# A change to a kernel

A Trainium2 kernel in raw Bass. Each change is traced through the code before it is run; then its result is given, and at the end why.

## The inputs

From the reference program:

~~~python
D_MODEL = 1024
BATCH = 1
SEQ = 1024
DEPTH = 1
DEC_BATCH = 8
DEC_SEQ = 1
PAST_LEN = 2048
PAGE_SIZE = 128
RW_HEADS = 8
RW_HEAD = 64
RW_WIDTH = RW_HEADS * RW_HEAD
DECAY_LORA = 64
AAA_LORA = 64
GATE_LORA = 128
RW_COLS = 3 * RW_WIDTH + DECAY_LORA + AAA_LORA + GATE_LORA
RW_GN_EPS = 1e-5 * RW_HEAD * RW_HEAD
DA_HEADS = 4
DA_QK = 64
DA_V = 2 * DA_QK
DA_QK_WIDTH = 2 * DA_HEADS * DA_QK
DA_V_WIDTH = DA_HEADS * DA_V
DA_COLS = 2 * DA_QK_WIDTH + DA_V_WIDTH
GATE_COLS = 2 * D_MODEL
IN_COLS = RW_COLS + DA_COLS + GATE_COLS
D_FF = 128 * ((8 * D_MODEL // 3 + 127) // 128)
ROPE_THETA = 10000.0
Q_BLOCK = 128
NORM_EPS = 1e-6
F32 = jnp.float32
kernel_name = "rwkv7_diffattn_macaron_hybrid_step"
~~~

The reference program's inputs, by name, type and shape:

~~~text
x_prompt: float32 [1, 1024, 1024]
x_sample: float32 [8, 1, 1024]
cache_k: float32 [1, 160, 128, 8, 64]
cache_v: float32 [1, 160, 128, 4, 128]
state_wkv: float32 [1, 8, 8, 64, 64]
state_shift: float32 [1, 8, 1792]
page_table: int32 [8, 16]
ffn1_norm: float32 [1, 1024]
ffn1_up: float32 [1, 1024, 5632]
ffn1_down: float32 [1, 2816, 1024]
mix_norm: float32 [1, 1024]
w_in: float32 [1, 1024, 5376]
gate_bias: float32 [1, 2048]
rw_mu: float32 [1, 1792]
rw_w0: float32 [1, 512]
rw_w2: float32 [1, 64, 512]
rw_a0: float32 [1, 512]
rw_a2: float32 [1, 64, 512]
rw_g2: float32 [1, 128, 512]
rw_k_k: float32 [1, 512]
rw_k_a: float32 [1, 512]
rw_r_k: float32 [1, 8, 64]
rw_ln_w: float32 [1, 512]
rw_ln_b: float32 [1, 512]
da_lq1: float32 [1, 64]
da_lk1: float32 [1, 64]
da_lq2: float32 [1, 64]
da_lk2: float32 [1, 64]
da_subln: float32 [1, 512]
w_proj_a: float32 [1, 512, 1024]
w_proj_b: float32 [1, 512, 1024]
w_out: float32 [1, 1024, 1024]
ffn2_norm: float32 [1, 1024]
ffn2_up: float32 [1, 1024, 5632]
ffn2_down: float32 [1, 2816, 1024]
final_norm: float32 [1024]
~~~

## The kernel

This version passes the check below. Parts that the changes do not touch are left out, as marked.

~~~python
import concourse.bass as bass
from concourse import mybir
from concourse.alu_op_type import AluOpType as ALU
from contextlib import ExitStack
import math
import numpy as np
F32 = mybir.dt.float32
F32R = mybir.dt.float32r
I32 = mybir.dt.int32
ACT = mybir.ActivationFunctionType
AX = mybir.AxisListType.X
ds = bass.ds
P = 128
D = 1024
KT = D // P
# ... lines 16 to 18 left out
NCH = 3
# ... lines 20 to 23 left out
RW_COLS = 3 * RW + 256
ZT = RW_COLS // P
HP = 4
QT0, VT0, GT0 = ZT, ZT + 2 * HP, ZT + 3 * HP
GT = 2 * KT
C = 128
NC = NP // C
# ... lines 31 to 39 left out
LEVELS = 5
# ... lines 41 to 59 left out
def shape_constants():
# ... lines 61 to 78 left out
    put("pair_st", ((s // 2 == t // 2) & (s < t)) * 1.0)
    for l in range(LEVELS):
        half = 2 << l
        put(f"level{l}", ((s // (2 * half) == t // (2 * half)) & (s // half % 2 == 0) & (t // half % 2 == 1)) * 1.0)
# ... lines 83 to 89 left out
UNITS = ZT + GT
# ... lines 91 to 93 left out
SIDE = sorted([(1, 3, "rows", 0, 0), (1, 4, "rows", 1, 0), (2, 1, "self", 0, 0), (15, 3, "z_rows", 0, 0)]
              + [(HALF_OF[4 * b], 6, "q", b, 0) for b in range(NS)]
              + [(u + part, 1 + 3 * j, ("w", "a", "kk", "back")[part], h, j)
                 for h, u in enumerate(PREP_AT) for part in range(4) for j in range(1 if part == 2 else 3)])
NSIDE = len(SIDE)
SIDE_AT = {}
for _i, _piece in enumerate(SIDE):
    SIDE_AT[_piece[2:]] = _i + 1
LINES = [
# ... lines 103 to 111 left out
    [("x_moved0", 9), ("kv_moved0", 8), ("probs_made", 64), ("ck_t1_moved", NC * LEVELS)],
    [("x_moved1", 9), ("kv_moved1", 8), ("w_moved", 32), ("y_root", 1)],
    [("x_high", 9), ("side_moved", NSIDE), ("o_moved", 32), ("ck_tok_moved", 24), ("ya_high", NCH)],
    [("x_squared", 9), ("lam_exp", 1), ("z_act", 2), ("s_exp", 2), ("osum_moved", NS), ("ck_r_moved", NC), ("yb_high", NCH)],
    [("rstd_moved", 3), ("kk_scaled", HP), ("o_sq", 1), ("ck_u_moved", 2 * NC), ("merge_high", KT)],
    [("kk_sq", HP), ("ck_y_out", NC), ("y_moved1", 4)], [("ck_lo_moved", NC), ("o_root", 1)],
    [("tok_clear", 1), ("par_moved", 2), ("lam_prod", 1), ("x_scaled", 9), ("rope_done", 8), ("z_place", ZT), ("neg_max", 64),
     ("ck_lt", NC), ("yb_full", NCH), ("merge_full", KT), ("y_moved0", 5)],
    [("x_low", 9), ("vsam_made", HP), ("z_last", ZT), ("w_ready", 32), ("ck_aka", NC), ("yb_split", NCH),
     ("merged", KT)],
    [("ksam_made", 1), ("s_self_prod", 1), ("s_max_part", 1), ("s_shifted", 2), ("s_sum_part", 1),
# ... lines 123 to 129 stand in the diff
     ("o_sums", 1), ("ck_dy", NC * LEVELS), ("wkv_trans", 1), ("y_parts", 4 * NCH), ("tok_summed", 1)],
    [("side_made", NSIDE), ("w_trans_lo", 32), ("ck_tok", 24)],
    [("w_trans_hi", 16), ("ck_t1", NC * LEVELS)],
    [("o_done", 32), ("ck_dx", NC * (LEVELS - 1)), ("merge_a", KT)],
    [("value_used", 32), ("ck_r", NC)], [("osum_trans", NS), ("ck_u", 16)],
    [("z_diff", ZT), ("ck_mask", NC * LEVELS)], [("b_made", HP), ("ck_at", NC)], [("kp_made", HP), ("ck_bt", NC)],
# ... lines 136 to 160 left out
    def at(self, name, n):
        return self[name], n + self.base.get(name, 0)
def build(nc, A):
    ctx = ExitStack()
    with ctx:
        ev = Events(nc, ctx)
# ... lines 167 to 169 left out
        def at(name, cols, offset=None, dt=F32):
            if offset is None:
                offset = place[0]
                place[0] = (place[0] + cols * 4 + 31) // 32 * 32
            return nc.alloc_sbuf_tensor_at(name, [P, cols], dt, offset=offset)
# ... lines 175 to 179 left out
        def tiles(name, first, n, dt=F32):
# ... lines 181 to 205 left out
        def K(name, n=None):
            width = n or dict(CONST_COLS)[name]
            first = CONST_AT[name]
            if first >= CONST_AT[LOOP_CONSTS]:
                first -= CONST_AT[LOOP_CONSTS]
                return masks[:, first:first + width]
            return const[:, first:first + width]
# ... lines 213 to 273 left out
        aka, akr, arb = [both_heads(C) for _ in range(3)]
        Xs, Ys, btm = [[both_heads(64) for _ in range(2)] for _ in range(3)]
        bts, kts = [[per_head(C) for _ in range(2)] for _ in range(2)]
        LT, LO, T1s, Rs, Us = [both_heads(64) for _ in range(5)]
        vtok, ktok, btok, Pinv = [per_head(C) for _ in range(4)]
# ... lines 279 to 306 left out
        PS = ctx.enter_context(nc.psum_tensor("ps", [P, 8, 512], F32))
# ... lines 308 to 311 left out
        def ps4(bank, first=0, n=64):
# ... lines 313 to 360 left out
        def over_heads(a):
            return a.unsqueeze(1).broadcast_to([a.shape[0], HP, a.shape[1]])
        def over_blocks(a):
            return a.unsqueeze(1).broadcast_to([a.shape[0], 2 * HP, a.shape[1]])
        def over_both(a):
            return a.unsqueeze(1).unsqueeze(1).broadcast_to([a.shape[0], 2, HP, a.shape[1]])
        def heads8(a):
            return a.rearrange("p x h n -> p (x h) n")
        halves = (slice(0, 64), slice(64, 128))
# ... lines 370 to 372 left out
        def settle(eng):
            if eng is nc.scalar:
                nc.scalar.activation(idle[:, 0:1], idle[:, 1:2], ACT.Copy)
            else:
                nc.gpsimd.tensor_tensor(idle[:, 2:3], idle[:, 1:2], idle[:, 1:2], ALU.add)
            eng.drain()
        STEPS = 8 * HP
        FILL_STEP = [s for s in range(HP, STEPS - 2) for _ in range(2 if s in (17, 19, 22, 25, 26, 28) else 1)]
        def level(c, l):
            return c * LEVELS + l + 1
        def by_head(bank):
# ... lines 384 to 391 stand in the diff
        DS_PS, Y_PS = ps4(3), ps4(4, 0, C)
        FIRST = 4 * HP
        def score_at(step, m):
            return m * 512 + step % 2 * 1024 if step < FIRST else m * 1024
        VIEW_SC = SC.rearrange("p (b g m) -> p b g m", b=NS, g=PAGES)
# ... lines 397 to 399 left out
        def _(sp):
# ... lines 401 to 437 left out
            for n in range(UNITS + 2):
                if n < UNITS:
                    m = Z_ORDER[n] if n < ZT else GT0 + n - ZT
# ... lines 441 to 494 left out
        def _(pool):
# ... lines 496 to 513 left out
            for h in range(HP):
                pool.wait_ge(*ev.at("rope_done", HP + h + 1))
                pool.dma_start(k_save[h], Kr[:, h, :]).then_inc(ev["k_saved"], 16)
                for half in range(2):
                    pool.wait_ge(*ev.at(f"kv_moved{half}", h + 1))
                    pool.dma_start(rows4("k_prompt", half, h), kst[half]).then_inc(ev[f"k_stored{half}"], 16)
            for half in range(2):
                pool.wait_ge(*ev.at(f"kv_moved{half}", 2 * HP))
                pool.dma_start(A["v_prompt"][0, 0, half * 512:half * 512 + 512].rearrange("(t p) h d -> p t (h d)", p=P),
                               Vtok[:, 4 * half:4 * half + 4, :]).then_inc(ev["v_stored"], 16)
# ... lines 524 to 526 left out
            def spill_z(n):
# ... lines 528 to 530 left out
                pool.wait_ge(*ev.at("z_mixed", n + 1))
# ... lines 532 to 535 left out
            for n in range(UNITS):
# ... lines 537 to 544 left out
                if n >= ZT:
                    pool.wait_ge(*ev.at(f"gate_made{s}", p - ZPAIRS + 1))
                    pool.dma_start(g_save[n - ZT], T[:, s, :]).then_inc(ev[f"gate_saved{s}"], 16)
                for h in range(HP):
                    if PREP_AT[h] + 4 == n:
                        pool.wait_ge(*ev.at("cum_made", 2 * h + 2))
                        pool.dma_start(cum_save[h], cum).then_inc(ev["prep_stored"], 16)
                        pool.wait_ge(*ev.at("kk_made", h + 1))
# ... lines 553 to 560 left out
                if n == 16:
                    pool.wait_ge(*ev.at("side_moved", SIDE_AT["z_rows", 0, 0]))
                    pool.dma_start(A["shift_prompt"][0].rearrange("b (m p) -> (b m) p", p=P), zrow[0:ZT, :])\
                        .then_inc(ev["z_rows_stored"], 16)
                    pool.dma_start(A["shift_sample"][0].rearrange("b (m p) -> (b m) p", p=P), zrow[ZT:9 * ZT, :])\
# ... lines 566 to 572 left out
            pool.wait_ge(*ev.at("z_stored0", 16 * ring_before(ZT)))
            pool.wait_ge(*ev.at("z_stored1", 16 * ring_before(ZT + 1)))
# ... lines 575 to 598 left out
            def mask(c, l):
                n = c * LEVELS + l
                if n >= 2:
                    pool.wait_ge(*ev.at("ck_t1", n - 1))
                nc.gpsimd.tensor_tensor(heads8(btm[n % 2]), heads8(LT), over_blocks(K(f"level{l}")), ALU.mult)\
                    .then_inc(ev["ck_mask"], 1)
            def first_masks(c):
                pool.wait_ge(*ev.at("ck_lt", c + 1))
                mask(c, 0)
# ... lines 608 to 615 stand in the diff
                pool.wait_ge(*ev.at(done, 16 * HP))
            pool.wait_ge(*ev.at("masks_loaded", 16))
            pool.wait_ge(*ev.at("w_trans_lo", STEPS - 1))
            pool.wait_ge(*ev.at("w_trans_hi", STEPS - 1 - 4 * HP))
            pool.wait_ge(*ev.at("value_used", 4 * NS))
# ... lines 621 to 644 left out
            pool.wait_ge(*ev.at("ya_split", NCH))
# ... lines 646 to 656 left out
            pool.wait_ge(*ev.at("yb_split", NCH))
# ... lines 658 to 666 left out
        def _(act):
            sc = nc.scalar
            def split(s, c):
                act.wait_ge(*ev.at(f"w_loaded{s}", (c + 1) * 32))
                act.wait_ge(*ev.at(f"unit_done{s}", c))
                sc.activation(whi[s], stg[s], ACT.Copy).then_inc(ev[f"w_high{s}"], 1)
# ... lines 673 to 676 left out
            for t in range(10):
                n = P if t < 8 else NS
                if t < 9:
                    for half in range(2):
                        act.wait_ge(*ev.at("x_trans", 2 * t + half + 1))
                        sc.activation(X[:, 4 * half:4 * half + 4, t * P:t * P + n],
                                      PS[:, 6 + half, 0:4 * n].rearrange("p (k n) -> p k n", k=4), ACT.Copy)\
                            .then_inc(ev[f"x_moved{half}"], 1)
                if t:
                    b = slice((t - 1) * P, (t - 1) * P + (P if t < 9 else NS))
                    act.wait_ge(*ev.at("x_scaled", t))
                    sc.activation(H[0][:, :, b], turned(t - 1), ACT.Copy).then_inc(ev["x_high"], 1)
# ... lines 689 to 700 left out
            for half in range(2):
                sc.activation(rstd[:, 512 * half:512 * half + 512], PS[:, 6 + half, :], ACT.Copy).then_inc(ev["rstd_moved"], 1)
            act.wait_ge(*ev.at("rstd_rows", 2))
            sc.activation(rstd[:, NP:NT], PS[:, 6, 0:NS], ACT.Copy).then_inc(ev["rstd_moved"], 1)
            def x_final(m, k, c):
                name, acc = NORMS[m]
                act.wait_ge(*ev.at(f"psum_free{k % 2}", c + 1))
                if m < 2:
                    sc.activation(H[0][:, k, :], X[:, k, :], ACT.Copy, scale=param(name, k)).then_inc(ev["h_high"], 1)
# ... lines 710 to 712 left out
                if m == 2:
                    sc.activation(X[:, k, :], X[:, k, :], ACT.Copy, scale=param(name, k)).then_inc(ev["y_scaled"], 1)
# ... lines 715 to 718 left out
            def ffn(first, pairs, m):
                for gi, (j0, n) in enumerate(GROUPS):
                    def up(i, head=False):
# ... lines 722 to 731 left out
                        sc.activation(flat(G[0][:, ds(i, 1), :]), T[:, 1, :], ACT.Copy).then_inc(ev["ff_high"], 1)
# ... lines 733 to 750 left out
            def move_rows(i):
                for half in range(2):
                    act.wait_ge(*ev.at("kv_trans", 2 * i + half + 1))
                    if i < HP:
                        if i:
                            act.wait_ge(*ev.at(f"k_stored{half}", 16 * i))
# ... lines 757 to 759 left out
                    sc.activation(dst, PS[:, 6 + half, :].rearrange("p (t n) -> p t n", t=4), ACT.Copy)\
                        .then_inc(ev[f"kv_moved{half}"], 1)
# ... lines 762 to 770 left out
            def side_move(i, k, kind, a, j):
                act.wait_ge(*ev.at("side_made", i + 1))
                src, third = PS[:, 6 + i % 2, :], slice(j * CH, (j + 1) * CH)
                if kind == "rows":
                    sc.activation(srows[0:NS, 512 * a:512 * a + 512], src[0:NS], ACT.Copy).then_inc(ev["side_moved"], 1)
                if kind == "q":
                    if a >= 2:
                        act.wait_ge(*ev.at("k_used1", 2 * (a - 1)))
                    sc.activation(qrow[a % 2], src, ACT.Copy).then_inc(ev["side_moved"], 1)
# ... lines 780 to 784 left out
                if kind == "z_rows":
                    act.wait_ge(*ev.at("z_stored0", 16 * ring_before(ZT)))
                    sc.activation(zrow[0:9 * ZT, :], src[0:9 * ZT, 0:P], ACT.Copy).then_inc(ev["side_moved"], 1)
# ... lines 788 to 798 left out
                if kind == "back":
                    now = slice(3 * j * P, 3 * j * P + 3 * P if j < 2 else NT)
                    sc.activation(fac[:, now], src[:, 0:now.stop - now.start], ACT.Copy).then_inc(ev["side_moved"], 1)
            def squares(h):
                if h:
                    act.wait_ge(*ev.at("prep_stored", 4 * 16 * h))
                act.wait_ge(*ev.at("z_mixed", 2 + h + 1))
                sc.activation(kkh, kf[:, h, :], ACT.Copy, scale=param("rw_k_k", h)).then_inc(ev["kk_scaled"], 1)
# ... lines 807 to 816 left out
            def factors(h):
                act.wait_ge(*ev.at("kk_made", h + 1))
# ... lines 819 to 823 left out
            for n in range(UNITS):
# ... lines 825 to 827 left out
                if n == 2:
                    act.wait_ge(*ev.at("z_mixed", 2))
# ... lines 830 to 847 left out
            sc.activation(wsam, wsam, ACT.Exp, scale=LOGDECAY).then_inc(ev["w_sample"], 1)
            sc.activation(span, span, ACT.Exp, scale=LOGDECAY).then_inc(ev["ck_span"], 1)
            def sample_exp():
                act.wait_ge(*ev.at("s_shifted", 2))
                sc.activation(SC, SC, ACT.Exp, scale=SCALE).then_inc(ev["s_exp"], 1)
                sc.activation(sexp, sself, ACT.Exp, scale=SCALE).then_inc(ev["s_exp"], 1)
            def probs(step):
# ... lines 855 to 859 left out
                for m in range(2):
                    act.wait_ge(*ev.at("neg_max", 2 * step + m + 1))
                    b = score_at(step, m)
                    sc.activation(pr[:, s, m, 0:n], PSf[:, b:b + n], ACT.Exp,
                                  bias=small[:, 16 + 4 * s + m:17 + 4 * s + m], scale=SCALE,
                                  accum_out=small[:, 18 + 4 * s + m:19 + 4 * s + m]).then_inc(ev["probs_made"], 1)
            def decays(c):
# ... lines 867 to 869 left out
                for h in range(HP):
                    last = sc.activation(Pb[:, h, :], CUMX[h][:, c, :], ACT.Exp, scale=LOGDECAY)
                last.then_inc(ev["ck_p"], 1)
                for h in range(HP):
                    last = sc.activation(Pinv[:, h, :], CUMX[h][:, c, 1:C + 1], ACT.Exp, scale=-LOGDECAY)
                last.then_inc(ev["ck_p"], 1)
            probs(0)
            for step in range(STEPS):
# ... lines 878 to 884 left out
                sc.activation(wT[s][:, 0:n], PSf[:, 4 * 512:4 * 512 + n], ACT.Copy).then_inc(ev["w_moved"], 1)
# ... lines 886 to 893 left out
                sc.activation(Q[:, step % HP, qi * P:(qi + 1) * P], PS[:, 6, 0:P], ACT.Copy)
                if step and step % HP == 0:
                    sc.activation(rmix[:, (qi - 1) * P:qi * P], PS[:, 6, P:2 * P], ACT.Copy, scale=1.0 / P).then_inc(ev["o_rows"], 1)
                if step == STEPS - 1:
                    sc.activation(rmix[0:96, qi * P:NP], PS[0:96, 6, P:2 * P], ACT.Copy, scale=1.0 / P)
# ... lines 899 to 901 left out
                for b in range(NS):
                    if FILL_STEP[4 * b + 3] == step:
                        act.wait_ge(*ev.at("value_used", 4 * b + 4))
                        sc.activation(osum, PS[:, 7, :], ACT.Copy).then_inc(ev["osum_moved"], 1)
            def move(c, k, dst):
                act.wait_ge(*ev.at("ck_tok", 3 * c + k + 1))
# ... lines 908 to 918 stand in the diff
            act.wait_ge(*ev.at("o_sums", 1))
            sc.activation(rmix[96:P, NP - P:NP], PS[96:P, 3, 0:P], ACT.Copy, scale=1.0 / P)
            sc.activation(rmix[:, NP:NT], PS[:, 3, P:P + NS], ACT.Copy, scale=1.0 / P).then_inc(ev["o_rows"], 1)
            for c in range(NC + 1):
                p = c - 1
                if c < NC:
                    t1_move(c, 0)
                if c:
                    act.wait_ge(*ev.at("ck_r", p + 1))
                    sc.activation(Rs, R_PS, ACT.Copy).then_inc(ev["ck_r_moved"], 1)
                    if c == NC:
                        act.wait_ge(*ev.at("y_sample_in", 1))
                        sc.activation(Bf[:, :, NP:NT], CUM[:, :, NP:NT], ACT.Square).then_inc(ev["y_sample_sq"], 1)
                    solution(p, 0)
                if c < NC:
                    t1_move(c, 1)
                    act.wait_ge(*ev.at("ck_lo", c + 1))
                    sc.activation(LO[halves[0]], LO_PS[halves[0]], ACT.Copy).then_inc(ev["ck_lo_moved"], 1)
                if c:
                    solution(p, 1)
                if c < NC:
                    t1_move(c, 2)
                if c:
                    act.wait_ge(*ev.at("ck_y", p + 1))
                    sc.activation(CUM[:, :, p * C:(p + 1) * C], Y_PS, ACT.Copy)
                    sc.activation(Bf[:, :, p * C:(p + 1) * C], Y_PS, ACT.Square).then_inc(ev["ck_y_out"], 1)
                if c < NC:
                    t1_move(c, 3)
                    move(c, 0, vtok)
# ... lines 948 to 956 left out
            for j in range(NCH):
                b = third_of(j)
                act.wait_ge(*ev.at("y_used", 2 * NCH + j + 1))
                sc.activation(YA[0][:, :, b], CUM[:, :, b], ACT.Copy).then_inc(ev["ya_high"], 1)
            act.wait_ge(*ev.at("wkv_stored", 16))
            for j in range(NCH):
                b = third_of(j)
                act.wait_ge(*ev.at("yb_full", j + 1))
                sc.activation(YB[0][:, :, b], ybonus[:, :, b], ACT.Copy).then_inc(ev["yb_high"], 1)
            split(0, AT_MERGE)
            def merge(i, end):
                for s in range(2):
# ... lines 969 to 971 left out
                    sc.activation(flat(M[0][:, ds(i * 2 + s, 1), :]), T[:, 0, :], ACT.Copy).then_inc(ev["merge_high"], 1)
# ... lines 973 to 980 left out
            for t in range(1, 9, 2):
# ... lines 982 to 985 left out
                sc.activation(yout[t % 4], PSf[:, b:b + 1024], ACT.Copy, scale=tok[:, t:t + 1]).then_inc(ev["y_moved1"], 1)
        @block.vector
        def _(dve):
            ev.prime(dve, "vector")
            v = nc.vector
            def in_turn(instruction):
                dve.drain()
# ... lines 993 to 999 left out
            in_turn(v.tensor_copy(zshift, PS[:, 5, P:P + NS * ZT].rearrange("p (b m) -> p b m", m=ZT)).then_inc(ev["par_moved"], 1))
# ... lines 1001 to 1018 left out
            in_turn(v.tensor_scalar(tok, tok, 1.0 / D, EPS, ALU.mult, ALU.add).then_inc(ev["tok_mean"], 1))
# ... lines 1020 to 1022 left out
            def x_final(m, k):
# ... lines 1024 to 1029 left out
                if k:
                    in_turn(v.tensor_tensor(acc, acc, T[:, k % 2, :], ALU.add).then_inc(ev["sq_added"], 1))
            def norm_end(m):
                acc = NORMS[m][1]
                dve.wait_ge(*ev.at("sq_summed", m + 1))
                in_turn(v.tensor_scalar(ch3(acc), dense[1], 1.0 / D, EPS, ALU.mult, ALU.add).then_inc(ev["mean_made"], 1))
# ... lines 1036 to 1080 left out
            def rope(dst, u):
# ... lines 1082 to 1087 left out
                in_turn(v.tensor_tensor(dst, dst, T[:, s, :], ALU.add).then_inc(ev["rope_done"], 1))
# ... lines 1089 to 1154 left out
            def unit_keys(h):
                dve.wait_ge(*ev.at("side_moved", SIDE_AT["back", h, 2]))
                in_turn(v.tensor_tensor(kkh, kkh, fac, ALU.mult).then_inc(ev["kk_made"], 1))
            q_diag(0)
            split(1, AT_Z)
            for n in range(UNITS):
# ... lines 1161 to 1186 left out
                if n < ZT:
                    dve.wait_ge(*ev.at("z_diff", n + 1))
                    in_turn(v.scalar_tensor_tensor(zm, zm, param("rw_mu", m), z, ALU.mult, ALU.add).then_inc(ev["z_mixed"], 1))
# ... lines 1190 to 1233 left out
            def maxima(step):
# ... lines 1235 to 1237 left out
                for a, k in ((0, 2),) if qi < 4 else ((0, 1), (1, 1)):
# ... lines 1239 to 1242 left out
                    in_turn(v.tensor_tensor(diag, diag, K("causal").unsqueeze(1).broadcast_to([P, k, P]), ALU.add))
# ... lines 1244 to 1247 left out
            def o_inverse(qi):
                b = slice(qi * P, (qi + 1) * P if qi < 7 else NT)
                dve.wait_ge(*ev.at("o_rows", qi + 1))
                in_turn(v.tensor_scalar(rmix[:, b], rmix[:, b], 0.0, EPS, ALU.max, ALU.add))
# ... lines 1252 to 1281 left out
            def wide(name):
                return K(name).unsqueeze(1).broadcast_to([P, 2 * HP, C])
            def blocks(c):
                x = heads8(Xs[c % 2])
                dve.wait_ge(*ev.at("ck_blocks", c + 1))
                if c:
                    dve.wait_ge(*ev.at("ck_mask", level(c - 1, LEVELS - 1)))
                in_turn(v.tensor_tensor(LT, ABA_PS, over_both(K("strict_neg")), ALU.mult).then_inc(ev["ck_lt"], 1))
# ... lines 1290 to 1307 stand in the diff
                in_turn(v.tensor_tensor(new, Ss[p % 2], DS_PS, ALU.add))
                in_turn(v.tensor_tensor(new, new, bc(span[:, :, p:p + 1], 64), ALU.mult).then_inc(ev["ck_s"], 1))
                if p + 1 < NC:
                    mean = mean8[:, 0:HP]
                    in_turn(v.tensor_reduce(mean, new, AX, ALU.add))
                    in_turn(v.scalar_tensor_tensor(Sc[(p + 1) % 2], mean.unsqueeze(2).broadcast_to([P, HP, 64]), -1.0 / 64, new,
                                                   ALU.mult, ALU.add).then_inc(ev["ck_sc"], 1))
            def centred_values(c):
                dve.wait_ge(*ev.at("ck_tok_moved", 3 * c + 1))
                in_turn(v.tensor_reduce(mean8, vtok.rearrange("p h (x n) -> p (h x) n", x=2), AX, ALU.add))
                mean = mean8.rearrange("p (h x) -> p h x", h=HP).unsqueeze(3).broadcast_to([P, HP, 2, 64])
                in_turn(v.tensor_scalar(mean8, mean8, 1.0 / 64, None, ALU.mult))
                in_turn(v.tensor_tensor(Bf[:, :, c * C:(c + 1) * C].rearrange("p h (x n) -> p h x n", x=2),
                                        vtok.rearrange("p h (x n) -> p h x n", x=2), mean, ALU.subtract).then_inc(ev["ck_vc"], 1))
            def centred_solution(p):
                dve.wait_ge(*ev.at("ck_u_moved", 2 * p + 2))
                in_turn(v.tensor_reduce(mean8, heads8(Us), AX, ALU.add))
                mean = mean8.rearrange("p (x h) -> p x h", x=2).unsqueeze(3).broadcast_to([P, 2, HP, 64])
                in_turn(v.tensor_scalar(mean8, mean8, 1.0 / 64, None, ALU.mult))
                in_turn(v.tensor_tensor(KKn[:, :, p * C:(p + 1) * C].rearrange("p h (x n) -> p x h n", x=2), Us, mean, ALU.subtract)
                        .then_inc(ev["ck_uc"], 1))
            def token_rows(p):
# ... lines 1330 to 1332 left out
                in_turn(v.tensor_scalar(Rf[:, 0, cols], PS[:, 7, 0:n], 0.0, GN_EPS, ALU.max, ALU.add))
# ... lines 1334 to 1336 left out
            def state_step(k):
# ... lines 1338 to 1344 left out
                if part == 1:
                    in_turn(v.tensor_reduce(sa, stm, AX, ALU.add))
# ... lines 1347 to 1355 left out
                if part == 6:
                    in_turn(v.tensor_tensor(S, S, stm, ALU.add).then_inc(ev["state_new"], 1))
                if part == 7:
                    in_turn(v.tensor_tensor(stm, S, row, ALU.mult).then_inc(ev["row_used"], 1))
                if part == 8:
                    in_turn(v.tensor_reduce(ysam[:, h, :], stm, AX, ALU.add).then_inc(ev["y_sample"], 1))
# ... lines 1362 to 1368 left out
            for c in range(NC + 1):
                p = c - 1
                if c < NC:
                    level_sums(c, 0)
                    dve.wait_ge(*ev.at("ck_aka_made", c + 1))
                    in_turn(v.tensor_tensor(heads8(aka), heads8(AKA_PS), wide("strict"), ALU.mult).then_inc(ev["ck_aka"], 1))
                else:
                    dve.wait_ge(*ev.at("y_sample_sum", 1))
                    in_turn(v.scalar_tensor_tensor(CUM[:, :, NP:NT], PS[:, 5, 0:HP * NS].rearrange("p (h b) -> p h b", h=HP), -1.0 / 64,
                                                   ysam, ALU.mult, ALU.add).then_inc(ev["y_sample_in"], 1))
# ... lines 1379 to 1391 left out
                if c < NC:
# ... lines 1393 to 1396 left out
                    in_turn(v.tensor_tensor(heads8(akr), heads8(AKR_PS), wide("incl"), ALU.mult).then_inc(ev["ck_akr"], 1))
                    level_sums(c, 4)
                    dve.wait_ge(*ev.at("ck_abr_made", c + 1))
                    in_turn(v.tensor_tensor(heads8(arb), heads8(ABR_PS), wide("incl"), ALU.mult).then_inc(ev["ck_arb"], 1))
# ... lines 1401 to 1406 left out
            def ya_low(j):
                b = third_of(j)
                dve.wait_ge(*ev.at("ya_high", j + 1))
                in_turn(v.tensor_tensor(YA[1][:, :, b], CUM[:, :, b], YA[0][:, :, b].bitcast(F32), ALU.subtract)
                        .then_inc(ev["ya_split"], 1))
# ... lines 1412 to 1426 left out
            for j in range(NCH):
# ... lines 1428 to 1430 left out
                in_turn(v.scalar_tensor_tensor(CUM[:, HP - 1, b], CUM[:, HP - 1, b], param("rw_ln_b", HP - 1), gate[:, HP - 1],
                                               ALU.add, ALU.mult).then_inc(ev["y_used"], 1))
                if j:
                    ya_low(j - 1)
            for j in range(NCH):
                b, scale = third_of(j), spread_at(3 * NCH + j)
# ... lines 1437 to 1446 left out
            def merge(i, end):
                for s in range(2):
# ... lines 1449 to 1454 left out
                    in_turn(v.tensor_tensor(ch3(T[:, 0, :]), ch3(ga), dense[0], ALU.mult).then_inc(ev["merge_a_free"], 1))
# ... lines 1456 to 1458 left out
                    in_turn(v.tensor_tensor(T[:, 0, :], T[:, 0, :], T[:, 1, :], ALU.add).then_inc(ev["merge_full"], 1))
# ... lines 1460 to 1463 left out
            for k in range(KT):
# ... lines 1465 to 1469 left out
                in_turn(v.tensor_tensor(ch3(X[:, k, :]), ch3(X[:, k, :]), dense[s], ALU.add).then_inc(ev[f"psum_free{s}"], 1))
# ... lines 1471 to 1473 left out
            in_turn(v.tensor_scalar(tok[:, 0:8], PS[:, 6, 0:8], 1.0 / D, EPS, ALU.mult, ALU.add).then_inc(ev["tok_mean"], 1))
# ... lines 1475 to 1488 left out
        def _(pe):
# ... lines 1490 to 1513 left out
            def norm_sum(m):
                pe.wait_ge(*ev.at("sq_added", (m + 1) * (KT - 1)))
                pe.wait_ge(*ev.at("psum_free1", (AT_QK, AT_FFN2)[m]))
                column_sums(1, K("ones"), NORMS[m][1]).then_inc(ev["sq_summed"], 1)
# ... lines 1518 to 1525 left out
            def turn_x(t):
                n = P if t < 8 else NS
                pe.wait_ge(*ev.at(f"x_loaded{t}", 16))
                for half in range(2):
                    if t:
                        pe.wait_ge(*ev.at(f"x_moved{half}", t))
# ... lines 1532 to 1597 left out
            def turn_rows(i):
# ... lines 1599 to 1602 left out
                for half in range(2):
                    if i:
                        pe.wait_ge(*ev.at(f"kv_moved{half}", i))
# ... lines 1606 to 1610 left out
            for u in range(3 * HP):
# ... lines 1612 to 1615 left out
                if u == 2:
                    pe.wait_ge(*ev.at("lam_prod", 1))
                    mm(PS[:, 7, 0:1], K("top_ones"), small[:, 2:3], start=True, stop=True)
                    mm(PS[:, 7, 1:2], K("bottom_ones"), small[:, 2:3], start=True, stop=True).then_inc(ev["lam_sums"], 1)
# ... lines 1620 to 1624 left out
            def side_piece(i, k, kind, a, j):
# ... lines 1626 to 1641 left out
                if kind == "z_rows":
                    pe.wait_ge(*ev.at("z_last", ZT))
# ... lines 1644 to 1674 left out
            def sample_sums():
                pe.wait_ge(*ev.at("s_sum_part", 1))
                pe.wait_ge(*ev.at("k_used1", 4 * NS // 2))
                mm(PS[:, 7, 0:64], K("ones"), smaxp, start=True, stop=True).then_inc(ev["s_sum"], 1)
# ... lines 1679 to 1715 left out
            for step in range(8 * HP):
# ... lines 1717 to 1725 left out
                for t in range(qi + 1):
                    last = nc.tensor.transpose(PS[:, 4 + t // 4, (t % 4) * P:(t % 4 + 1) * P],
                                               pr[:, s, 0, t * P:(t + 1) * P], K("ident"))
# ... lines 1729 to 1751 left out
            def blocks(c):
                art, bt = ar[c % 2], bts[c % 2]
# ... lines 1754 to 1757 left out
                for h in range(HP):
                    for x, t in SQUARES:
                        q, s = halves[x], halves[t]
                        mm(ABA_PS[s, x, h], bt[q, h, s], art[q, h, 0, s], start=True, stop=True)
                for h in range(HP):
                    for x, t in SQUARES:
                        q, s = halves[x], halves[t]
                        last = mm(L_PS[s, x, h], art[q, h, 0, s], bt[q, h, s], start=True, stop=True)
                last.then_inc(ev["ck_blocks"], 1)
            def lower_products(c, l):
                m, x = btm[(c * LEVELS + l) % 2], Xs[c % 2]
                pe.wait_ge(*ev.at("ck_mask", level(c, l)))
                if l == 0:
# ... lines 1771 to 1780 stand in the diff
                pe.wait_ge(*ev.at("ck_t1_moved", level(c, l)))
                if l == 0:
                    pe.wait_ge(*ev.at("ck_y_first", c + 1))
# ... lines 1784 to 1793 stand in the diff
                        for q in halves:
                            last = mm(DY_PS[q, a, h], T1s[q, a, h], y[q, a, h], start=True, stop=True)
                last.then_inc(ev["ck_dy"], 1)
            def grams(out, left, right, done):
                for h in range(HP):
                    for x, q in enumerate(halves):
                        last = mm(out[:, x, h], left[q, h, :], right[q, h, :], start=True, stop=True)
                last.then_inc(ev[done], 1)
            def turn(c, k, src):
                for h in range(HP):
                    last = nc.tensor.transpose(TOK_PS[k][:, h], src[:, h], K("ident"))
                last.then_inc(ev["ck_tok"], 1)
            def right_side(p):
                art, old = ar[p % 2], Ss[p % 2]
                pe.wait_ge(*ev.at("ck_tok_moved", 3 * p + 3))
# ... lines 1809 to 1825 stand in the diff
                if c < NC:
                    pe.wait_ge(*ev.at("ck_lo_moved", c + 1))
                for x, q in enumerate(halves):
                    for h in range(HP):
                        mm(DS_PS[q, h], ktok[:, h, q], vtok[:, h, q], start=True, stop=False)
                        last = mm(DS_PS[q, h], btok[:, h, q], Us[:, x, h], start=False, stop=True)
                last.then_inc(ev["ck_ds"], 1)
            def outputs(p):
                art, old = ar[p % 2], Sc[p % 2]
# ... lines 1835 to 1838 left out
                for h in range(HP):
                    for x, q in enumerate(halves):
                        mm(Y_PS[q, h], old[q, h, :], art[q, h, 1, :], start=(h == 0), stop=False)
                pe.wait_ge(*ev.at("ck_vc", p + 1))
                for h in range(HP):
                    for x, q in enumerate(halves):
                        mm(Y_PS[q, h], vc[:, h, q], akr[:, x, h], start=False, stop=False)
                pe.wait_ge(*ev.at("ck_uc", p + 1))
                for h in range(HP):
                    for x, q in enumerate(halves):
# ... lines 1849 to 1866 left out
            for h in range(HP):
                last = mm(PS[32 * h:32 * h + 1, 3, P:P + NS], K("ones")[:, 0:1], osq_sample[:, h, :], start=True, stop=True)
            last.then_inc(ev["o_sums"], 1)
            for c in range(NC + 1):
                p, run_level = c - 1, c < NC
                art, bt, kt = ar[c % 2], bts[c % 2], kts[c % 2]
# ... lines 1873 to 1876 left out
                if c == NC:
                    pe.wait_ge(*ev.at("y_sample", HP))
                    pe.wait_ge(*ev.at("ck_arb", NC))
                    mm(PS[:, 5, 0:HP * NS], K("block_ones"), flat(ysam), start=True, stop=True).then_inc(ev["y_sample_sum"], 1)
                if run_level:
                    level_products(c, 0)
                if c:
# ... lines 1884 to 1890 stand in the diff
                        pe.wait_ge(*ev.at("ck_arb", c))
                    else:
                        pe.wait_ge(*ev.at("ck_lt", 1))
                    grams(AKA_PS, kt, art[:, :, 0, :], "ck_aka_made")
                    lower_products(c, 1)
# ... lines 1896 to 1904 stand in the diff
                        pe.wait_ge(*ev.at("o_rows", 2 * HP))
                    for h in range(HP):
                        for x, q in enumerate(halves):
                            last = mm(LO_PS[halves[0], x, h], bt[q, h, halves[0]], art[q, h, 0, halves[1]], start=True, stop=True)
# ... lines 1909 to 1916 stand in the diff
                    state_change(p)
                if run_level:
                    level_products(c, 2)
                if c:
                    outputs(p)
# ... lines 1922 to 1937 left out
                else:
                    pe.wait_ge(*ev.at("ck_lo_moved", 1))
                grams(AKR_PS, kt, art[:, :, 1, :], "ck_akr_made")
# ... lines 1941 to 1947 left out
                grams(ABR_PS, bt, art[:, :, 1, :], "ck_abr_made")
                pe.wait_ge(*ev.at("ck_akr", c + 1))
                turn(c, 2, bt)
            pe.wait_ge(*ev.at("ck_s", NC + 1))
            for h in range(HP):
                last = nc.tensor.transpose(ps4(6, 0, P)[0:64, h], Ss[NC % 2][:, h], K("ident"))
            last.then_inc(ev["wkv_trans"], 1)
            pe.wait_ge(*ev.at("ck_rows_in", NC))
            for part in range(4 * NCH):
                kind, j = divmod(part, NCH)
# ... lines 1958 to 1960 left out
                if 2 <= part < 3 * NCH + 2:
                    pe.wait_ge(*ev.at("y_used", part - 1))
                if part == NCH:
# ... lines 1964 to 1982 left out
            pe.wait_ge(*ev.at("ya_split", NCH))
            pe.wait_ge(*ev.at("yb_full", 2))
            def merge(i, head=False):
                for s in range(2):
                    m = i * 2 + s
                    pe.wait_ge(*ev.at(f"w_split{s}", i + (AT_MERGE + 1)))
                    if not (head and s == 0):
                        pe.wait_ge(*ev.at("merge_a_free", m))
                    product(0, YA, HP, 0, s).then_inc(ev["merge_a"], 1)
                    if head and s == 0:
                        pe.wait_ge(*ev.at("yb_split", NCH))
# ... lines 1994 to 1998 left out
            pe.wait_ge(*ev.at("merge_a_free", KT))
# ... lines 2000 to 2045 left out
~~~

## The check

Each version is built for the chip and then run in the instruction-level simulator with its race detector on. The run must end, and the outputs must be finite and agree with the reference within bounds. A version can fail by a data race, a semaphore race, a deadlock, NaN or inf, wrong values, a read of memory that it has not written, or a refusal by the build. The simulator fills memory that was never written with NaN and refuses most reads of bytes that still belong to an earlier tile. The race detector takes semaphore waits and drains, with what follows from them, as order. Queue order serves between TensorE's matmuls and transposes, except in the row-tile case below; on another engine it does not order a compute instruction's write after an earlier compute instruction's read, whatever the distance. It also counts as data races, when nothing orders them, two engines on one PSUM bank and 32-partition quadrant, reads included; two matmuls from different row tiles of one tiling mode into one bank and quadrant; and two Pool instructions in which different Q7 cores both read or both write the same 16 partitions, the cores being counted from each operand's start partition. A wait on an engine's compute instruction covers its earlier compute instructions. Most reads of SBUF or PSUM bytes last written under another tensor's name are refused, padding included.

## Change 1, to the kernel above

~~~diff
--- before.py
+++ after.py
@@ -123,7 +123,7 @@
      ("s_weights", 2), ("o_sample", NS), ("ck_x", NC), ("wkv_made", 1)],
     [("q_diag", NS), ("ck_akr", NC)],
     [("wsam_made", HP), ("ck_arb", NC)], [("run_made", HP), ("ck_x_level", NC * (LEVELS - 1))],
-    [("kk_made", HP), ("ck_y_level", NC * LEVELS), ("ya_split", NCH), ("merge_a_free", KT)], [("z_mixed", ZT), ("ck_r_full", NC)],
+    [("kk_made", HP), ("ck_y_level", NC * LEVELS), ("ya_split", NCH), ("merge_a_free", KT)], [("z_mixed", ZT), ("ck_r_full", 2 * NC)],
     [("norm_inverse", HP), ("ck_s", NC + 1)],
     [("x_trans", 18), ("kv_trans", 16), ("scores_done", 32), ("ck_blocks", NC), ("y_trans", 9)],
     [("par_trans", 1), ("rstd_rows", 2), ("lam_sums", 1), ("s_sum", 1),
@@ -384,8 +384,11 @@
             return PS[:, bank, :].rearrange("p (x h n) -> p x h n", x=2, h=HP)
         def two_banks(bank, first):
             return PS[:, bank:bank + 2, first:first + HP * 64].rearrange("p x (h n) -> p x h n", h=HP)
-        T1_PS, DX_PS, DY_PS, U_PS = [by_head(b) for b in (0, 1, 2, 7)]
-        R_PS, LO_PS, L_PS, ABA_PS = [two_banks(b, n) for b, n in ((3, 0), (3, 256), (5, 0), (5, 256))]
+        def across(t, x):
+            return halves[t ^ x]
+        DY_PS, U_PS = by_head(2), by_head(7)
+        T1_PS, DX_PS, R_PS, LO_PS, L_PS, ABA_PS = [
+            two_banks(b, n) for b, n in ((0, 0), (0, 256), (3, 0), (3, 256), (5, 0), (5, 256))]
         AKA_PS, AKR_PS, ABR_PS = [PS[:, b:b + 2, :].rearrange("p x (h n) -> p x h n", h=HP) for b in (5, 3, 5)]
         heads = const[:, CONST_AT["top_ones"]:CONST_AT["top_ones"] + 2 * P].rearrange("p (a n) -> p a n", a=2)[:, :, 0]
         TOK_PS = [ps4(7, 0, C), ps4(7, 0, C), ps4(3, 0, C)]
@@ -608,8 +611,12 @@
                 if c >= 2:
                     pool.wait_ge(*ev.at("ck_u", 2 * c - 2))
                 y = heads8(Ys[c % 2])
-                nc.gpsimd.tensor_tensor(y, heads8(LT), over_blocks(K("pair_st")), ALU.mult).then_inc(ev["ck_y_pair"], 1)
-                pool.wait_ge(*ev.at("ck_y_pair", c + 1))
+                pair = over_heads(K("pair_st"))
+                nc.gpsimd.tensor_tensor(Ys[c % 2][:, 0], LT[:, 0], pair, ALU.mult).then_inc(ev["ck_y_pair"], 1)
+                for t, q in enumerate(halves):
+                    pool.wait_ge(*ev.at("ck_y_pair", 3 * c + t + 1))
+                    nc.gpsimd.tensor_tensor(Ys[c % 2][across(t, 1), 1], LT[q, 1], pair[q], ALU.mult).then_inc(ev["ck_y_pair"], 1)
+                pool.wait_ge(*ev.at("ck_y_pair", 3 * c + 3))
                 nc.gpsimd.tensor_tensor(y, y, over_blocks(K("ident_stack")), ALU.add).then_inc(ev["ck_y_first"], 1)
                 mask(c, 1)
             for done in ("kk_back", "b_back", "kp_back", "r_back"):
@@ -908,11 +915,12 @@
                 sc.activation(dst, TOK_PS[k], ACT.Copy).then_inc(ev["ck_tok_moved"], 1)
             def t1_move(c, l):
                 act.wait_ge(*ev.at("ck_t1", level(c, l)))
-                sc.activation(heads8(T1s), heads8(T1_PS), ACT.Copy).then_inc(ev["ck_t1_moved"], 1)
+                sc.activation(T1s, T1_PS, ACT.Copy).then_inc(ev["ck_t1_moved"], 1)
             def solution(p, half):
                 act.wait_ge(*ev.at("ck_u", 2 * p + half + 1))
-                q = halves[half]
-                sc.activation(heads8(Us)[q], heads8(U_PS)[q], ACT.Copy, scale=-1.0).then_inc(ev["ck_u_moved"], 1)
+                for x in range(2):
+                    last = sc.activation(Us[halves[half], x], U_PS[across(half, x), x], ACT.Copy, scale=-1.0)
+                last.then_inc(ev["ck_u_moved"], 1)
             act.wait_ge(*ev.at("o_sample", NS))
             sc.activation(osq_sample, Q[:, :, NP:NT], ACT.Square).then_inc(ev["o_sq"], 1)
             decays(1)
@@ -1290,18 +1298,19 @@
                 in_turn(v.tensor_tensor(Xs[c % 2], L_PS, over_both(K("pair_ts_neg")), ALU.mult))
                 in_turn(v.tensor_tensor(x, x, over_blocks(K("ident_stack")), ALU.add).then_inc(ev["ck_x"], 1))
             def level_sums(c, l):
-                x, y = heads8(Xs[c % 2]), heads8(Ys[c % 2])
+                y = heads8(Ys[c % 2])
                 if l < LEVELS - 1:
                     dve.wait_ge(*ev.at("ck_dx", c * (LEVELS - 1) + l + 1))
-                    in_turn(v.tensor_tensor(x, x, heads8(DX_PS), ALU.add).then_inc(ev["ck_x_level"], 1))
+                    in_turn(v.tensor_tensor(Xs[c % 2], Xs[c % 2], DX_PS, ALU.add).then_inc(ev["ck_x_level"], 1))
                 dve.wait_ge(*ev.at("ck_dy", level(c, l)))
                 in_turn(v.tensor_tensor(y, y, heads8(DY_PS), ALU.add).then_inc(ev["ck_y_level"], 1))
                 if 1 <= level(c, l) - 1 <= 9 * HP:
                     state_step(level(c, l) - 2)
             def full_side(p):
-                q = halves[1]
                 dve.wait_ge(*ev.at("ck_lu", p + 1))
-                in_turn(v.tensor_tensor(Rs[q], Rs[q], R_PS[q], ALU.add).then_inc(ev["ck_r_full"], 1))
+                for x in range(2):
+                    q = across(1, x)
+                    in_turn(v.tensor_tensor(Rs[q, x], Rs[q, x], R_PS[q, x], ALU.add).then_inc(ev["ck_r_full"], 1))
             def next_state(p):
                 new = Ss[(p + 1) % 2]
                 dve.wait_ge(*ev.at("ck_ds", p + 1))
@@ -1771,10 +1780,10 @@
                     pe.wait_ge(*ev.at("ck_x", c + 1))
                 else:
                     pe.wait_ge(*ev.at("ck_x_level", c * (LEVELS - 1) + l))
-                for a in range(2):
-                    for h in range(HP):
-                        for q in halves:
-                            last = mm(T1_PS[q, a, h], m[q, a, h], x[q, a, h], start=True, stop=True)
+                for h in range(HP):
+                    for t, q in enumerate(halves):
+                        for a in range(2):
+                            last = mm(T1_PS[across(t, a), a, h], m[q, a, h], x[q, a, h], start=True, stop=True)
                 last.then_inc(ev["ck_t1"], 1)
             def level_products(c, l):
                 y = Ys[c % 2]
@@ -1784,10 +1793,11 @@
                 if level(c, l) > 1:
                     pe.wait_ge(*ev.at("ck_y_level", level(c, l) - 1))
                 if l < LEVELS - 1:
-                    for a in range(2):
-                        for h in range(HP):
-                            for q in halves:
-                                last = mm(DX_PS[q, a, h], y[q, a, h], T1s[q, a, h], start=True, stop=True)
+                    for h in range(HP):
+                        for t, q in enumerate(halves):
+                            for a in range(2):
+                                r = across(t, a)
+                                last = mm(DX_PS[q, a, h], y[r, a, h], T1s[r, a, h], start=True, stop=True)
                     last.then_inc(ev["ck_dx"], 1)
                 for a in range(2):
                     for h in range(HP):
@@ -1809,17 +1819,21 @@
                 pe.wait_ge(*ev.at("ck_aka", p + 1))
                 pe.wait_ge(*ev.at("ck_s", p + 1))
                 for h in range(HP):
-                    for x, q in enumerate(halves):
-                        mm(R_PS[:, x, h], art[q, h, 0, :], old[q, h, :], start=(h == 0), stop=False)
-                for x in range(2):
-                    for h in range(HP):
-                        last = mm(R_PS[:, x, h], aka[:, x, h], vtok[:, h, halves[x]], start=False, stop=(h == HP - 1))
+                    mm(R_PS[:, 0, h], art[halves[0], h, 0, :], old[halves[0], h, :], start=(h == 0), stop=False)
+                    for t, q in enumerate(halves):
+                        mm(R_PS[across(t, 1), 1, h], art[halves[1], h, 0, q], old[halves[1], h, :], start=(h == 0), stop=False)
+                for h in range(HP):
+                    mm(R_PS[:, 0, h], aka[:, 0, h], vtok[:, h, halves[0]], start=False, stop=(h == HP - 1))
+                for h in range(HP):
+                    for t, q in enumerate(halves):
+                        last = mm(R_PS[across(t, 1), 1, h], aka[:, 1, h, q], vtok[:, h, halves[1]], start=False, stop=(h == HP - 1))
                 last.then_inc(ev["ck_r"], 1)
-            def solve(p, q):
+            def solve(p, t):
                 y = Ys[p % 2]
-                for x in range(2):
-                    for h in range(HP):
-                        last = mm(U_PS[q, x, h], y[q, x, h], Rs[q, x, h], start=True, stop=True)
+                for h in range(HP):
+                    for x in range(2):
+                        r = across(t, x)
+                        last = mm(U_PS[r, x, h], y[r, x, h], Rs[r, x, h], start=True, stop=True)
                 last.then_inc(ev["ck_u"], 1)
             def state_change(p):
                 pe.wait_ge(*ev.at("ck_u_moved", 2 * p + 2))
@@ -1884,7 +1898,7 @@
                     pe.wait_ge(*ev.at("ck_r_moved", p + 1))
                     pe.wait_ge(*ev.at("ck_y_level", level(p, LEVELS - 1)))
                     pe.wait_ge(*ev.at("ck_akr", p + 1))
-                    solve(p, halves[0])
+                    solve(p, 0)
                 if run_level:
                     pe.wait_ge(*ev.at("ck_kt", c + 1))
                     if c:
@@ -1896,9 +1910,9 @@
                 if c:
                     pe.wait_ge(*ev.at("ck_u_moved", 2 * p + 1))
                     pe.wait_ge(*ev.at("ck_lo_moved", p + 1))
-                    for x in range(2):
-                        for h in range(HP):
-                            last = mm(R_PS[halves[1], x, h], LO[halves[0], x, h], Us[halves[0], x, h], start=True, stop=True)
+                    for h in range(HP):
+                        for x in range(2):
+                            last = mm(R_PS[across(1, x), x, h], LO[halves[0], x, h], Us[halves[0], x, h], start=True, stop=True)
                     last.then_inc(ev["ck_lu"], 1)
                 if run_level:
                     if c == 0:
@@ -1909,8 +1923,8 @@
                     last.then_inc(ev["ck_lo"], 1)
                     level_products(c, 1)
                 if c:
-                    pe.wait_ge(*ev.at("ck_r_full", p + 1))
-                    solve(p, halves[1])
+                    pe.wait_ge(*ev.at("ck_r_full", 2 * p + 2))
+                    solve(p, 1)
                 if run_level:
                     lower_products(c, 2)
                 if c:
~~~

### Trace

1. The hunks in order.
   - Events table: `ck_r_full` goes from `NC` to `2 * NC`.
   - PSUM map: `across(t, x)` returns `halves[t ^ x]`. `T1_PS` becomes banks 0 and 1, columns 0–255; `DX_PS` becomes banks 0 and 1, columns 256–511. `R_PS` and `LO_PS` stay in banks 3 and 4, `DY_PS` in bank 2, `U_PS` in bank 7.
   - Pool: the first `Ys` product becomes three instructions with waits on `ck_y_pair` at 3c+1, 3c+2 and 3c+3. For x=1 the partition halves are swapped.
   - ScalarE: `t1_move` reads two banks; `solution` makes two activations per half.
   - VectorE: `level_sums` reads `DX_PS` in two banks; `full_side` makes two adds on `across(1, x)`.
   - TensorE: `lower_products`, `level_products`, `right_side`, `solve` and the `LO`×`Us` products get new row and column halves. The wait before `solve(p, 1)` is now 2p+2.

2. Events. `full_side(p)` increments `ck_r_full` twice, so after p it stands at base+2p+2, which is what `pe.wait_ge(*ev.at("ck_r_full", 2 * p + 2))` asks. It is last on its line, so no later base sits on it there. `ck_y_pair` now counts 3 per chunk, and no printed table line names it; nothing is concluded from it.

3. Pool, c=0. The x=0 product runs on 128 partitions, so core k writes partitions 16k and up. The t=0 piece reads `LT[0:64, 1]` and writes `Ys[0][64:128, 1]`, so cores 0–3 write partitions 64–127, which cores 4–7 wrote just before. Is that a Pool core race? The wait at 1 closes it, and it covers the earlier `mask(0, 0)`, which read `LT`. The t=1 piece waits at 2 and writes `Ys[0][0:64, 1]`. The identity add waits at 3 and again runs on 128 partitions. For c=2 the three waits are at 7, 8 and 9, and the reuse of `Ys[0]` is held by `ck_u` at 2c−2=2, the end of `solve(0, 1)`. All four 64-row pieces of `Ys[c % 2]` are written before `ck_y_first`.

4. `lower_products`. `T1_PS[across(t, a), a, h]` takes rows `halves[t]`. Bank 0 (a=0): partitions 0–63 from rows 0–63, 64–127 from rows 64–127. Bank 1 (a=1): partitions 64–127 from rows 0–63, 0–63 from rows 64–127. Each bank half has one row tile.
   `DX_PS[q, a, h]` with r=`across(t, a)`: bank 0 is straight; in bank 1, partitions 0–63 come from rows 64–127 and 64–127 from rows 0–63. That is the same pairing as `T1_PS`, so sharing the banks brings in no second row tile.

5. Do the engines collide in banks 0 and 1? ScalarE reads `T1_PS` after `ck_t1`, and DX starts only after `ck_t1_moved`. VectorE reads `DX_PS` after `ck_dx`, and the next T1 product waits on `ck_x_level`. The last level makes no DX. Values: for a=1, `T1s` and `Ys` both hold logical half t at `across(t, 1)`, DX comes back straight for `Xs`, and DY stays swapped with `Ys`. The algebra is consistent.

6. `right_side`. For x=1 the products put logical half t at `across(t, 1)` in bank 4, from rows 64–127. At h=0 each quadrant pair receives its own `start`, and the later `aka` products add with 128 rows. The Trainium skill's PSUM page gives `first_mm` the bank and the quadrants written, so clearing two halves separately is sound.

7. `solve(p, t)`: `U_PS[r, x, h]` uses rows r and columns r, one row tile per half of bank 7. `solution(p, 0)` reads x=0 on partitions 0–63 and x=1 on 64–127 of that bank. Could `solve(p, 1)` write there meanwhile? It waits for `ck_r_full`, which follows `ck_lu`, and the `LO`×`Us` products wait for `ck_u_moved` at 2p+1. That settles bank 7 for these two. `Us` comes out straight, as `state_change` expects.

8. The `LO`×`Us` products at c=1, p=0:
   `mm(R_PS[across(1, x), x, h], LO[halves[0], x, h], Us[halves[0], x, h], ...)`.
   For x=0 the output is bank 3, partitions 64–127, columns 0–255, from rows 0–63. For x=1 `across(1, 1)` is `halves[0]`, so the output is bank 4, partitions 0–63, from rows 0–63. Before the change it was partitions 64–127 for both x.

9. What follows on TensorE? After `last.then_inc(ev["ck_lu"], 1)` come `if run_level:`, `if c == 0:` and its wait on `o_rows`. For c=1 that wait is skipped. Next is
   `mm(LO_PS[halves[0], x, h], bt[q, h, halves[0]], art[q, h, 0, halves[1]], ...)`.
   For x=1: bank 4, partitions 0–63, columns 256–511, from q=`halves[1]`, rows 64–127. These lines are all printed, and no wait stands among them.

10. Are the two sets of products ordered? Both are 64-row by 64-column products; step 8 writes bank 4 partitions 0–63 from the row tile at 0, step 9 writes the same bank and quadrants from the row tile at 64. Queue order does not serve across row tiles of one tiling mode, and the skill's PSUM page says different row tiles may not access one bank together and that software must synchronise them. The disjoint columns do not help, since a collision is by bank and quadrant. This is a data race.

11. The reader gives a second one. `full_side(0)` waits only for `ck_lu` at 1 and for x=1 reads `R_PS[halves[0], 1]`: bank 4, partitions 0–63. TensorE does not wait for `ck_r_full` until before `solve(p, 1)`, after the `LO_PS` products and `level_products(c, 1)`. So VectorE's read and TensorE's `LO_PS` writes share a bank and two quadrants with no order. In the earlier code the read was on partitions 64–127 and `LO_PS` on 0–63, so the quadrants kept them apart.

12. Could an earlier wait order them the other way? `ck_lo_moved` at p+1 concerns the previous chunk's `LO`. `ck_lo` for chunk 1 is raised by the very products in question. Neither puts `full_side(0)` before them. The same happens for every c from 1 to NC−1; at c=0 there is no `LO`×`Us` product and at c=NC no `LO_PS` write.

13. Remaining operands: VectorE's adds in `full_side` take one PSUM and one SBUF input on equal partitions; ScalarE's moves start at 0 or 64. Matmul operands share rows in each product. Nothing here points to a refusal by the build, and no printed wait forms a cycle.

14. Weighing: the values work out and the waits can be met, but swapping the halves for x=1 moves the `R_PS` update onto the quadrants of bank 4 that `LO_PS` uses. The row-tile conflict (step 10) and the VectorE/TensorE bank conflict (step 11) are unordered from c=1 whatever the schedule, so a data race is the forecast failure.

Verdict before the run: it fails with a data race (chance of passing: 4 in 100).

### Result

The version failed with a data race.

~~~text
PsumBankConflict: PSUM bank conflict (core 0): PE WRITE(ps) and the earlier PE WRITE(ps) both use PSUM bank 4, partitions 0-31, and nothing orders them: the earlier instruction is PE instruction #9104 and engine PE is only synchronized with PE instructions through #9072. PSUM collision: two Tensor Engine matmuls from different row tiles (stationary operands at SBUF partitions 0 and 64, tiling mode 64x64) write the same PSUM bank quadrant (partitions 0-63 and 0-63) without ordering. The PE array runs different row tiles of one tiling mode concurrently; on trn2 this is NRT error 1004 (PSUM_COLLISION) at 4 or more fp32 columns per matmul and silently wrong sums at 1-2 columns.
Prior Instruction I-16479 :  PE Matmult out=[dt.float32@ps_set+2240:[[4096, 64], [1, 64]]] in=[dt.float32@chunk_work4_120_set+448:[[2064, 64], [1, 64]], dt.float32@chunk_work3_119_set+3008:[[4096, 64], [1, 64]]] start_tensor_calc=True stop_tensor_calc=True tile_size=(64, 64) tile_position=(0, 0)  update:S[s_ck_lu]++1
Current Instruction I-16481 :  PE Matmult out=[dt.float32@ps_set+2304:[[4096, 64], [1, 64]]] in=[dt.float32@chunk_work_117_set+265280:[[4128, 64], [1, 64]], dt.float32@chunk_work3_119_set+262656:[[4096, 64], [1, 64]]] start_tensor_calc=True stop_tensor_calc=True tile_size=(64, 64) tile_position=(64, 0) 
~~~

## Trying a fix

Steps 8 to 11 found this: the earlier write, at 2240 (bank 4, column 192), is the last `LO`×`Us` product from rows 0–63; the current one, at 2304 (column 256), is the first x=1 `LO_PS` product from rows 64–127. Both use partitions 0–63.

~~~diff
--- before.py
+++ after.py
@@ -942,5 +942,7 @@
                     t1_move(c, 1)
                     act.wait_ge(*ev.at("ck_lo", c + 1))
-                    sc.activation(LO[halves[0]], LO_PS[halves[0]], ACT.Copy).then_inc(ev["ck_lo_moved"], 1)
+                    for x in range(2):
+                        last = sc.activation(LO[halves[0], x], LO_PS[across(0, x), x], ACT.Copy)
+                    last.then_inc(ev["ck_lo_moved"], 1)
                 if c:
                     solution(p, 1)
@@ -1920,5 +1922,5 @@
                     for h in range(HP):
                         for x, q in enumerate(halves):
-                            last = mm(LO_PS[halves[0], x, h], bt[q, h, halves[0]], art[q, h, 0, halves[1]], start=True, stop=True)
+                            last = mm(LO_PS[across(0, x), x, h], bt[q, h, halves[0]], art[q, h, 0, halves[1]], start=True, stop=True)
                     last.then_inc(ev["ck_lo"], 1)
                     level_products(c, 1)
~~~

`LO_PS` for x=1 moves to bank 4, partitions 64–127, written from rows 64–127. The `R_PS` update and VectorE's read keep partitions 0–63, so both conflicts end without a new wait. ScalarE copies that half back to `LO[halves[0], 1]`, and `ck_lo_moved` still rises once a chunk. The remaining risks are conflicts that the first stop hid; a pass is likelier than not. Chance of passing: 82 in 100.

The patched version passed the check.

The run confirms that the two edits together clear the check; the patched version was not run on a chip. The patch cures the fault: in bank 4 the x=1 `LO_PS` products and the `R_PS` update now have separate quadrants. It gives up one ScalarE instruction for two per chunk, with no wait added. A wait for `ck_r_full` before the `LO_PS` products would also order them, but VectorE's left-out order may make that a deadlock.

## Why change 1 failed

The rule is in the check, in the message and on the Trainium skill's PSUM page: TensorE's queue order does not serve across row tiles of one tiling mode in one bank and quadrant. Before the change the `R_PS` update used partitions 64–127 for both x, so the quadrants kept them apart. A chip would be harmed: the outputs are 64 columns wide, and the page gives error 1004 from 4 columns.

The trace in hindsight. Steps 8 to 10 decided it, and they hold. The c=1 of step 8 is likely the trip reported; the message gives no loop index.

The second conflict, step 11, was not run on its own. The patched version does not have it: `LO_PS` for x=1 is then on partitions 64–127 of bank 4, and for x=0 on partitions 0–63 of bank 3, while `full_side` reads the other half of each bank. Step 2 left open whether a left-out table line names `ck_y_pair`; the patched version leaves the table and those waits alone, and it passed.

To carry over. When a change moves a PSUM tensor to other partitions or banks, list every other tensor that shares its banks and compare bank, quadrant and row tile of each matmul, and of each other engine's read, that no wait separates. Disjoint columns and TensorE queue order do not protect matmuls from different row tiles of one tiling mode in one bank and quadrant.
